# A change to a kernel

A Trainium2 kernel in Tile. Each change is traced through the code before it is run; then its result is given, and at the end why.

## The reference

~~~python
import jax, jax.numpy as jnp
from jax import lax
import numpy as np
D_MODEL = 1024
BATCH = 1
SEQ = 2048
DEPTH = 1
D_MIX = D_MODEL
D_CONV = D_MIX // 2
CONV_HEADS = 8
CONV_WIDTH = 3
D_POOL = D_MIX - D_CONV
POOL_WINDOWS = (2, 4, 8, 16)
N_POOL_GROUPS = len(POOL_WINDOWS)
D_POOL_GROUP = D_POOL // N_POOL_GROUPS
D_IN_PROJ = 3 * D_CONV + D_POOL
N_EXPERT_GROUPS = 4
EXPERTS_PER_GROUP = 8
N_EXPERTS = N_EXPERT_GROUPS * EXPERTS_PER_GROUP
TOP_K = 2
D_EXPERT = D_MODEL // 2
EXPERT_BLOCK = 128
D_PLE = 256
DEEPNORM_ALPHA = (2 * DEPTH) ** 0.25
DEEPNORM_BETA = (8 * DEPTH) ** -0.25
LN_EPS = 1e-5
kernel_name = "hybrid_conv_pool_hmoe_encoder"
def _layernorm(x, g, b):
    xf = x.astype(jnp.float32)
    mu = jnp.mean(xf, axis=-1, keepdims=True)
    var = jnp.mean(jnp.square(xf - mu), axis=-1, keepdims=True)
    y = (xf - mu) * lax.rsqrt(var + LN_EPS)
    return (y * g.astype(jnp.float32) + b.astype(jnp.float32)).astype(x.dtype)
def _centred_mean_minus_self(u, window):
    S = u.shape[1]
    left = window // 2
    right = window - 1 - left
    cs = jnp.cumsum(u, axis=1)
    cs0 = jnp.pad(cs, ((0, 0), (1, 0), (0, 0)))
    cs_ext = jnp.pad(cs0, ((0, 0), (left, right), (0, 0)), mode="edge")
    hi = cs_ext[:, window:window + S]
    lo = cs_ext[:, :S]
    t = jnp.arange(S)
    cnt = (jnp.minimum(t + right + 1, S) - jnp.maximum(t - left, 0)).astype(jnp.float32)
    return (hi - lo) / cnt[None, :, None] - u
def _hybrid_mixer(xn, w_in, b_in, conv_w, pool_w, pool_scale, w_o):
    B, S, _ = xn.shape
    z = xn @ w_in + b_in
    h = z[..., :D_CONV]
    gate_b = z[..., D_CONV:2 * D_CONV]
    gate_c = z[..., 2 * D_CONV:3 * D_CONV]
    u = z[..., 3 * D_CONV:]
    v = gate_c * h
    v = lax.conv_general_dilated(
        v, conv_w[:, None, :], window_strides=(1,), padding=((1, 1),),
        dimension_numbers=("NWC", "WIO", "NWC"), feature_group_count=D_CONV)
    y_conv = gate_b * v
    ug = u.astype(jnp.float32).reshape(B, S, N_POOL_GROUPS, D_POOL_GROUP)
    pooled = jnp.stack(
        [_centred_mean_minus_self(ug[:, :, g], w) for g, w in enumerate(POOL_WINDOWS)],
        axis=2).astype(xn.dtype)
    y_pool = jnp.einsum("bsgc,gcd->bsgd", pooled, pool_w).reshape(B, S, D_POOL) * pool_scale
    return jnp.concatenate([y_conv, y_pool], axis=-1) @ w_o
def _hierarchical_moe(xn, w_rg, b_rg, w_re, b_re, w1, w3, w2):
    B, S, D = xn.shape
    N = B * S
    xf = xn.reshape(N, D)
    x32 = xf.astype(jnp.float32)
    g_probs = jax.nn.softmax(x32 @ w_rg.astype(jnp.float32) + b_rg.astype(jnp.float32), axis=-1)
    g_sel = jnp.argmax(g_probs, axis=-1)
    g_w = jnp.take_along_axis(g_probs, g_sel[:, None], axis=1)[:, 0]
    e_logits = jnp.einsum("nd,gde->nge", x32, w_re.astype(jnp.float32)) + b_re.astype(jnp.float32)
    e_logits = jnp.take_along_axis(e_logits, g_sel[:, None, None], axis=1)[:, 0]
    top_val, top_idx = lax.top_k(e_logits, TOP_K)
    top_w = jax.nn.softmax(top_val, axis=-1) * g_w[:, None]
    expert_id = (g_sel[:, None] * EXPERTS_PER_GROUP + top_idx).reshape(-1).astype(jnp.int32)
    token_id = jnp.repeat(jnp.arange(N, dtype=jnp.int32), TOP_K)
    gate_w = top_w.reshape(-1)
    A = N * TOP_K
    n_slots = -(-(A + N_EXPERTS * (EXPERT_BLOCK - 1)) // EXPERT_BLOCK) * EXPERT_BLOCK
    n_blocks = n_slots // EXPERT_BLOCK
    order = jnp.argsort(expert_id)
    e_sorted = expert_id[order]
    counts = jnp.bincount(expert_id, length=N_EXPERTS).astype(jnp.int32)
    start = jnp.cumsum(counts) - counts
    padded = (counts + EXPERT_BLOCK - 1) // EXPERT_BLOCK * EXPERT_BLOCK
    padded_end = jnp.cumsum(padded)
    padded_start = padded_end - padded
    rank = jnp.arange(A, dtype=jnp.int32) - start[e_sorted]
    dest = padded_start[e_sorted] + rank
    slot_token = jnp.full((n_slots,), N, jnp.int32).at[dest].set(token_id[order])
    slot_w = jnp.zeros((n_slots,), jnp.float32).at[dest].set(gate_w[order])
    block_starts = jnp.arange(n_blocks, dtype=jnp.int32) * EXPERT_BLOCK
    block_expert = jnp.minimum(jnp.searchsorted(padded_end, block_starts, side="right"),
                               N_EXPERTS - 1).astype(jnp.int32)
    x_pad = jnp.concatenate([xf, jnp.zeros((1, D), xf.dtype)], axis=0)
    xs = x_pad[slot_token].reshape(n_blocks, EXPERT_BLOCK, D)
    def expert_block(args):
        xb, e = args
        hb = jax.nn.silu(xb @ w1[e]) * (xb @ w3[e])
        return hb @ w2[e]
    ys = lax.map(expert_block, (xs, block_expert)).reshape(n_slots, D)
    ys = ys * slot_w.astype(ys.dtype)[:, None]
    out = jax.ops.segment_sum(ys, slot_token, num_segments=N + 1)[:N]
    return out.reshape(B, S, D)
def setup_inputs(seed: int = 0) -> dict:
    key = jax.random.key(seed)
    ks = jax.random.split(key, 32)
    L, D = DEPTH, D_MODEL
    def nrm(k, shape, scale):
        return jax.random.normal(k, shape, jnp.float32) * scale
    return {
        "x": nrm(ks[0], (BATCH, SEQ, D), 1.0),
        "p": nrm(ks[1], (DEPTH, BATCH, SEQ, D_PLE), 1.0),
        "ln0_g": 1.0 + nrm(ks[2], (D,), 0.02),
        "ln0_b": nrm(ks[3], (D,), 0.02),
        "w_in": nrm(ks[4], (L, D, D_IN_PROJ), D ** -0.5),
        "b_in": nrm(ks[5], (L, D_IN_PROJ), 0.02),
        "conv_w": nrm(ks[6], (L, CONV_WIDTH, D_CONV), CONV_WIDTH ** -0.5),
        "pool_w": nrm(ks[7], (L, N_POOL_GROUPS, D_POOL_GROUP, D_POOL_GROUP), D_POOL_GROUP ** -0.5),
        "pool_scale": 1.0 + nrm(ks[8], (L, D_POOL), 0.02),
        "w_o": nrm(ks[9], (L, D_MIX, D), DEEPNORM_BETA * D_MIX ** -0.5),
        "ln1_g": 1.0 + nrm(ks[10], (L, D), 0.02),
        "ln1_b": nrm(ks[11], (L, D), 0.02),
        "w_router_group": nrm(ks[12], (L, D, N_EXPERT_GROUPS), D ** -0.5),
        "b_router_group": nrm(ks[13], (L, N_EXPERT_GROUPS), 0.01),
        "w_router_expert": nrm(ks[14], (L, N_EXPERT_GROUPS, D, EXPERTS_PER_GROUP), D ** -0.5),
        "b_router_expert": nrm(ks[15], (L, N_EXPERT_GROUPS, EXPERTS_PER_GROUP), 0.01),
        "w1": nrm(ks[16], (L, N_EXPERTS, D, D_EXPERT), D ** -0.5),
        "w3": nrm(ks[17], (L, N_EXPERTS, D, D_EXPERT), D ** -0.5),
        "w2": nrm(ks[18], (L, N_EXPERTS, D_EXPERT, D), DEEPNORM_BETA * D_EXPERT ** -0.5),
        "w_ple_gate": nrm(ks[19], (L, D, D), D ** -0.5),
        "b_ple_gate": nrm(ks[20], (L, D), 0.02),
        "w_ple_proj": nrm(ks[21], (L, D_PLE, D), DEEPNORM_BETA * D_PLE ** -0.5),
        "ln2_g": 1.0 + nrm(ks[22], (L, D), 0.02),
        "ln2_b": nrm(ks[23], (L, D), 0.02),
    }
def reference(x, p, ln0_g, ln0_b, w_in, b_in, conv_w, pool_w, pool_scale, w_o,
              ln1_g, ln1_b, w_router_group, b_router_group, w_router_expert,
              b_router_expert, w1, w3, w2, w_ple_gate, b_ple_gate, w_ple_proj,
              ln2_g, ln2_b):
    x = _layernorm(x, ln0_g, ln0_b)
    for i in range(DEPTH):
        mix = _hybrid_mixer(x, w_in[i], b_in[i], conv_w[i], pool_w[i], pool_scale[i], w_o[i])
        x = _layernorm(DEEPNORM_ALPHA * x + mix, ln1_g[i], ln1_b[i])
        ffn = _hierarchical_moe(x, w_router_group[i], b_router_group[i], w_router_expert[i],
                                b_router_expert[i], w1[i], w3[i], w2[i])
        ple = jax.nn.sigmoid(x @ w_ple_gate[i] + b_ple_gate[i]) * (p[i] @ w_ple_proj[i])
        x = _layernorm(DEEPNORM_ALPHA * x + ffn + ple, ln2_g[i], ln2_b[i])
    return x
_drawn_inputs = setup_inputs
def setup_inputs(seed=0):
    import zlib
    import numpy as np
    out = dict(_drawn_inputs(seed))
    spreads = {}
    factors = {'b_in': 14.907,
     'pool_scale': 16.711,
     'b_router_group': 26.774,
     'b_router_expert': 21.541,
     'b_ple_gate': 29.364,
     'ln2_g': 22.755,
     'ln2_b': 23.357,
     'ln0_b': 4.147}
    for name, (base, spread) in spreads.items():
        noise = np.random.default_rng([zlib.crc32(name.encode()), seed]).standard_normal(out[name].shape)
        drawn = base * np.exp(spread * noise) if base else spread * noise
        out[name] = __import__('jax').numpy.asarray(drawn.astype(out[name].dtype))
    for name, factor in factors.items():
        out[name] = (out[name] * factor).astype(out[name].dtype)
    return out
~~~

## The kernel

This version passes the check below. Parts that the changes do not touch are left out, as marked.

~~~python
from collections import deque
from contextlib import ExitStack
import concourse.bass as bass
import concourse.tile as tile
from concourse import mybir
from concourse._compat import with_exitstack
F32 = mybir.dt.float32
F32R = mybir.dt.float32r
BF = mybir.dt.bfloat16
I32 = mybir.dt.int32
AF = mybir.ActivationFunctionType
OP = mybir.AluOpType
AX = mybir.AxisListType
N = 2048
D = 1024
KD = D // 128
NT = N // 128
CH = 512
NCK = N // CH
EPS = 1e-5
ALPHA = 2.0 ** 0.25
NE = 32
NF, NR, NY = 26, 9, 12
NZ = 6
ZW = 544
CAPS = [320, 256] + [192] * 10 + [128] * 20
FULL = [c // 128 for c in CAPS]
HALF = [c % 128 // 64 for c in CAPS]
FCUM = [sum(FULL[:r]) for r in range(NE + 1)]
HCUM = [sum(HALF[:r]) for r in range(NE + 1)]
HROW = FCUM[NE] * 128
NB = FCUM[NE] + (HCUM[NE] + 1) // 2
def most_further_blocks():
    best = 0
    for m in range(1, NE + 1):
        need = [0] * m
        for r in range(m - 1, -1, -1):
            need[r] = max(CAPS[r] + 1, need[r + 1] if r + 1 < m else 0)
        left = 2 * N - sum(need)
        if left >= 0 and need[0] <= N:
            best = max(best, sum(-(-(need[r] - CAPS[r]) // 128) for r in range(m)) + left // 128 + m)
    return best
NOV = most_further_blocks()
def interleave(a, b):
    out = []
    for i, v in enumerate(a):
        out.append(v)
        out += b[i * len(b) // len(a):(i + 1) * len(b) // len(a)]
    return out
MANY = [r for r in range(NE) if CAPS[r] > 128]
ORDER = interleave(MANY, [r for r in range(NE) if CAPS[r] <= 128])
class Slots:
    def __init__(self, *parts):
        self.runs, n = [], 0
        for m in parts:
            self.runs.append((n, m))
            n += m
        self.age = {i: i - n for i in range(n)}
        self.clock = 0
        self.limit = 999
    def places(self, m, align, late):
        n = sum(n for _, n in self.runs)
        for first, size in self.runs:
            for i in range(first, first + size - m + 1, align):
                if (late or i + m <= self.limit) and all(i + j in self.age for j in range(m)):
                    packed = self.limit < n and m == 1 and i < self.limit
                    yield i < self.limit, -i if packed else max(self.age[i + j] for j in range(m)), i
    def get(self, m=1, align=1, late=False):
        best = min(self.places(m, align, late), default=None)
        assert best is not None, "no free slot"
        i = best[2]
        for j in range(m):
            del self.age[i + j]
        return i
    def has(self, m=1, align=1, late=False):
        return next(self.places(m, align, late), None) is not None
    def add(self, first, n):
        self.runs.append((first, n))
        for i in range(first, first + n):
            self.age[i] = self.clock
    def drop(self, first, n):
        self.runs.remove((first, n))
        for i in range(first, first + n):
            del self.age[i]
    def free(self, i, m=1):
        for j in range(m):
            assert i + j not in self.age
            self.clock += 1
            self.age[i + j] = self.clock
class Parts:
    def __init__(self):
        self.parts = []
    def add(self, view, first, n):
        self.parts.append((view, first, n))
    def __getitem__(self, key):
        p, q, *rest = key
        lo = q.start if isinstance(q, slice) else q
        for view, first, n in reversed(self.parts):
            if first <= lo < first + n:
                q = slice(lo - first, q.stop - first) if isinstance(q, slice) else lo - first
                return view[(p, q, *rest)]
        raise IndexError(lo)
class Background:
    def __init__(self):
        self.jobs = []
    def add(self, gen, rate=1.0):
        self.jobs.append([gen, rate, 0.0])
    def step(self):
        for job in list(self.jobs):
            job[2] += job[1]
            while job[2] >= 1.0:
                job[2] -= 1.0
                if next(job[0], DONE) is DONE:
                    self.jobs.remove(job)
                    break
    def forget(self, gen):
        self.jobs = [job for job in self.jobs if job[0] is not gen]
    def drain(self):
        while self.jobs:
            self.step()
DONE = object()
def wait(slots, m=1, align=1, keep=0, late=False):
    n = 0
    while len(slots.age) < m + keep or not slots.has(m, align, late):
        n += 1
        assert n < 10000, "no slot"
        yield
@with_exitstack
def hybrid_conv_pool_hmoe_encoder(ctx, tc, x, p, ln0_g, ln0_b, w_in, b_in, conv_w, pool_w, pool_scale,
# ... lines 130 to 132 left out
    consts = ctx.enter_context(tc.tile_pool(name="consts", bufs=1))
    psum = ctx.enter_context(tc.tile_pool(name="psum", bufs=1, space=bass.MemoryType.PSUM))
    FB, RB = Parts(), Parts()
    FB.add(consts.tile([128, NF, 1024], F32R, name="FB"), 0, NF)
    RB.add(consts.tile([128, NR, 1024], F32, name="RB"), 0, NR)
    region = tc.tile_pool(name="region", bufs=1)
    FB.add(region.__enter__().tile([128, NY, 1024], F32R, name="FY"), NF, NY)
    ZB = consts.tile([128, NZ, ZW], F32, name="ZB")
    PS = psum.tile([128, 8, 512], F32, name="PS")
    SF, SR, SZ, SP = Slots(NF, NY), Slots(NR), Slots(NZ), Slots(8)
    def dram(name, shape):
        return nc.dram_tensor(name, shape, F32, kind="Internal").ap()
# ... lines 145 to 147 left out
    yd = dram("yd", ((NB + NOV) * 128, D))
    def flat(ap, *shape):
        step, dims = 1, []
        for s in reversed(shape):
            dims.insert(0, [step, s])
            step *= s
        return bass.AP(tensor=ap.tensor, offset=ap.offset, ap=dims)
    xf, outf = flat(x, N, D), flat(out, N, D)
    win = flat(w_in, D, 2 * D)
    wof = flat(w_o, D, D)
    def mm3(o, ah, al, bh, bl, start, stop):
        nc.tensor.matmul(o, ah, bh, start=start, stop=False)
        nc.tensor.matmul(o, ah, bl, start=False, stop=False)
        nc.tensor.matmul(o, al, bh, start=False, stop=stop)
    def bcast(ap, n):
        return bass.AP(tensor=ap.tensor, offset=ap.offset, ap=[[0, 128], [1, n]])
    ident = consts.tile([128, 128], F32, name="ident")
# ... lines 165 to 168 left out
    nc.vector.tensor_scalar(ident, ioi, 0.0, None, op0=OP.is_equal)
    SZ.free(io)
    mhalf = consts.tile([128, 4], F32, name="mhalf")
    nc.gpsimd.memset(mhalf, -0.5)
    stats = consts.tile([128, 8, 12], F32, name="stats")
    mv = consts.tile([128, 8, 2], F32, name="mv")
    rstd = consts.tile([128, 8], F32, name="rstd")
    nbias = consts.tile([128, 8], F32, name="nbias")
    halo = consts.tile([128, 4, 19], F32, name="halo")
    colsT = consts.tile([128, 32], F32, name="colsT")
    inv = consts.tile([128, 4, 16], F32, name="inv")
# ... lines 180 to 188 left out
    def logits_wait():
        need("logits3")
        yield
    def run(gen):
        for _ in gen:
            bg.step()
    def ln_stats(v):
        s = turn[0] = (turn[0] + 1) % 8
        nc.vector.bn_stats(stats[:, s, 0:6], v[:, 0:512])
        nc.vector.bn_stats(stats[:, s, 6:12], v[:, 512:1024])
        nc.vector.bn_aggr(mv[:, s], stats[:, s])
        nc.gpsimd.tensor_scalar(rstd[:, s:s + 1], mv[:, s, 1:2], EPS, None, op0=OP.add)
        nc.gpsimd.tensor_tensor(rstd[:, s:s + 1], rstd[:, s:s + 1], mhalf[:, 0:1], op=OP.pow)
        return s
    def ln_apply(v, s, g, b):
        nc.vector.scalar_tensor_tensor(v, v, mv[:, s, 0:1], g, op0=OP.subtract, op1=OP.mult)
        nc.vector.scalar_tensor_tensor(v, v, rstd[:, s:s + 1], b, op0=OP.mult, op1=OP.add)
    def split(hi, lo, src, eng=nc.vector):
        nc.scalar.copy(hi, src)
        eng.tensor_sub(lo, src, hi)
    def transpose8(src):
        b = SP.get(2, 2)
        v = PS[:, b:b + 2].rearrange("p a (k t) -> p (a k) t", t=128)
        for k in range(KD):
            nc.tensor.transpose(v[:, k], src[:, k * 128:(k + 1) * 128], ident)
        return b, v
    gr0, br0 = SR.get(), SR.get()
    xin = {}
    def load_x(t):
        xin[t] = SR.get()
        nc.sync.dma_start(RB[:, xin[t]], xf[t * 128:(t + 1) * 128, :])
# ... lines 220 to 222 left out
        hi = SF.get(4)
        yield from wait(SF, 4)
        lo = SF.get(4)
# ... lines 226 to 228 left out
        def fin(t):
            q = t % 4
            nc.gpsimd.dma_start(x0d[t * 128:(t + 1) * 128, :], RB[:, xin[t]])
            yield from wait(SP, 2, 2)
            b, v = transpose8(RB[:, xin[t]])
            yield
            split(vh[:, :, q * 128:(q + 1) * 128], vl[:, :, q * 128:(q + 1) * 128], v)
            SP.free(b, 2)
            SR.free(xin.pop(t))
            yield
        ts = range(4 * c, 4 * c + 4)
# ... lines 240 to 276 left out
        last = c == 2 * s + 1
# ... lines 278 to 363 left out
        j, t0, n, ph, pl = pend.popleft()
# ... lines 365 to 404 left out
    def load_wo():
        for k in range(KD):
# ... lines 407 to 409 left out
            yield
            yield from wait(SF, late=True)
            hi = SF.get(late=True)
            yield from wait(SF, late=True)
            lo = SF.get(late=True)
            split(FB[:, hi], FB[:, lo], RB[:, r])
# ... lines 416 to 418 left out
    def after(n, gen):
        for _ in range(n):
            yield
        yield from gen
    zero_rows = list(range(HROW + HCUM[NE] * 64, (NB + NOV) * 128, 128))
    jobs = {}
    def start(name, gen, rate):
        jobs[name] = gen
        bg.add(gen, rate)
    def need(name):
        if name in jobs:
            gen = jobs.pop(name)
            n = 0
            while next(gen, DONE) is not DONE:
                n += 1
                if n > 40:
                    bg.step()
            bg.forget(gen)
# ... lines 437 to 490 left out
    brc = consts.tile([128, 1], F32, name="brc")
# ... lines 492 to 494 left out
    L = SR.get()
    LG = RB[:, L, :NT * 36].rearrange("p (t e) -> p t e", e=36)
    yT, xr = {}, {}
    def load_y(t):
# ... lines 499 to 506 left out
        yield
        yield from wait(SF, late=True)
        hi = SF.get(late=True)
        yield from wait(SF, late=True)
        lo = SF.get(late=True)
        split(FB[:, hi], FB[:, lo], RB[:, r])
# ... lines 513 to 516 left out
    def chunk_views(c):
        h, l = x1T[c]
        return [FB[:, q:q + 4].rearrange("p a (k t) -> p (a k) t", t=CH) for q in (h, l)]
# ... lines 520 to 538 left out
        while c not in x1T:
# ... lines 540 to 563 left out
    def router(c):
        vh, vl = chunk_views(c)
        b = SP.get()
        for k in range(KD):
            mm3(PS[:, b], wrhv[:, k], wrlv[:, k], vh[:, k], vl[:, k], k == 0, k == KD - 1)
            yield
        start(f"logits{c}", logits(c, b), 1.0)
# ... lines 571 to 584 left out
    def iota(name, shape, pattern, base=0, mult=0, dt=F32):
        v = consts.tile([128] + shape, dt, name=name)
        nc.gpsimd.iota(v, pattern=pattern, base=base, channel_multiplier=mult,
                       allow_small_or_imprecise_dtypes=True)
        return v
# ... lines 590 to 596 left out
    before = consts.tile([128, 128], BF, name="before")
    nc.vector.tensor_scalar(before, jpv, 0.0, None, op0=OP.is_gt)
    SZ.free(jp)
    ones = consts.tile([128, 128], BF, name="ones")
    nc.vector.memset(ones, 1.0)
    OH = consts.tile([128, 3, NT, NE], BF, name="OH")
    GW = consts.tile([128, 2, NT], F32, name="GW")
    SLF = consts.tile([128, 2, NT], F32, name="SLF")
    SLI = consts.tile([128, 2, NT], I32, name="SLI")
    BLK = consts.tile([128, 2, NT], F32, name="BLK")
    POS = consts.tile([128, 2, NT], F32, name="POS")
    TBI = consts.tile([128, NB], I32, name="TBI")
    TBH = consts.tile([64, NB - FCUM[NE]], I32, name="TBH")
    EOR = consts.tile([128, NE], I32, name="EOR")
    sm = RB[:, L, 576:736]
    e32 = RB[:, L, 576:896].rearrange("p (i e) -> p i e", e=NE)
    OEND = consts.tile([128, NE], F32, name="OEND")
    novi = consts.tile([128, 1], I32, name="novi")
    ctr = consts.tile([128, 1], F32, name="ctr")
    def first_max(dst, val, best, n):
        nc.vector.tensor_tensor(dst, val, best[:, :, None].to_broadcast([128, 4, n]), op=OP.is_ge)
        nc.vector.tensor_tensor(dst, dst, down[:, None, 8 - n:8].to_broadcast([128, 4, n]), op=OP.mult)
        nc.vector.tensor_reduce(best, dst, axis=AX.X, op=OP.max)
        nc.vector.tensor_tensor(dst, dst, best[:, :, None].to_broadcast([128, 4, n]), op=OP.is_equal)
    def expm(dst, tmp):
        nc.scalar.activation(dst, dst, AF.Tanh, scale=0.5)
        nc.vector.tensor_scalar(tmp, dst, -1.0, 1.0, op0=OP.mult, op1=OP.add)
        nc.vector.reciprocal(tmp, tmp)
        nc.vector.scalar_tensor_tensor(dst, dst, 1.0, tmp, op0=OP.add, op1=OP.mult)
    def route(c):
        T = slice(4 * c, 4 * c + 4)
# ... lines 628 to 655 left out
        nc.scalar.activation(d, d, AF.Tanh, scale=0.5)
# ... lines 657 to 666 left out
    def table(dst, rk, cum, shift, tmp):
        val = cum[shift:shift + NE]
        slope = [val[i + 1] - val[i] for i in range(NE - 1)]
        nc.vector.tensor_scalar(dst, rk, float(slope[0]), float(val[0]), op0=OP.mult, op1=OP.add)
        for i in range(1, NE - 1):
            if slope[i] != slope[i - 1]:
                nc.vector.tensor_scalar(tmp, rk, -float(i), 0.0, op0=OP.add, op1=OP.max)
                nc.vector.scalar_tensor_tensor(dst, tmp, float(slope[i] - slope[i - 1]), dst, op0=OP.mult, op1=OP.add)
    def dispatch():
        yield from wait(SP, 2, 2, keep=1)
        b0 = SP.get(2, 2)
        b1, b2 = SP.get(), b0 + 1
# ... lines 679 to 780 left out
        nc.vector.tensor_copy(TBH, PS[64:128, b2, FCUM[NE]:NB])
        SP.free(b2)
        yield
    w1f, w3f, w2f = flat(w1, NE, D, 512), flat(w3, NE, D, 512), flat(w2, NE, 512, D)
    wpg, wpp, pf = flat(w_pg, D, D), flat(w_pp, 256, D), flat(p, N, 256)
    wt = {}
    raws = deque()
    def expert_src(reg, i):
        if i < 8:
            f, k = (w1f, w3f)[i // 4], 2 * (i % 4)
            return f[bass.ds(reg, 1)][:, k * 128:(k + 2) * 128, :].rearrange("o (k p) f -> p (o k) f", p=128)
        return w2f[bass.ds(reg, 1)][:, (i - 8) * 128:(i - 7) * 128, :].rearrange("o p f -> p (o f)")
    def embed_src(i):
        h, q = divmod(i, 5)
        rows = wpg[2 * q * 128:(2 * q + 2) * 128] if q < 4 else wpp
        return rows[:, h * 512:(h + 1) * 512].rearrange("(k p) f -> p k f", p=128)
    def load_weights(items):
        regs = {}
        for kind, r, which in items:
            for i in which:
                while len(SR.age) <= rkeep[0] + rclaims[0] + (4 if (kind, r) == ("P", 3) else 0):
                    yield
                if kind == "A" and i == 0:
                    while not routed:
                        yield
                    regs[r] = nc.sync.value_load(EOR[0:1, r:r + 1], min_val=0, max_val=NE - 1)
                q = SR.get()
                nc.sync.dma_start(RB[:, q] if kind == "B" else RB[:, q].rearrange("p (k f) -> p k f", f=512),
                                  embed_src(i) if kind == "P" else expert_src(regs[r], i))
                raws.append((kind, r, i, q))
                yield
    def split_weights():
        while True:
            while not raws:
                yield
            while sum(i < SF.limit for i in SF.age) < 2 + claims[0]:
                yield
            while raws[0][:2] == ("P", 3) and not ended:
                yield
            kind, r, i, q = raws.popleft()
            hi, lo = SF.get(), SF.get()
            if kind == "P" and i % 5 == 4:
                nc.scalar.mul(FB[:, hi], RB[:, q], 0.5)
                nc.vector.scalar_tensor_tensor(FB[:, lo], RB[:, q], 0.5, FB[:, hi], op0=OP.mult, op1=OP.subtract)
            else:
                split(FB[:, hi], FB[:, lo], RB[:, q], nc.gpsimd if kind == "P" and r < 2 and i % 2 else nc.vector)
            SR.free(q)
            wt[kind, r, i] = (hi, lo)
            yield
    claims, rclaims = [0], [0]
    rkeep, routed, ended = [3], [], []
    def claimed(n):
        yield from wait(SF, keep=n - 1)
        claims[0] -= n
        return [SF.get() for _ in range(n)]
    def weight(kind, r):
        def get(i):
            n = 0
            while (kind, r, i) not in wt:
                bg.step()
                n += 1
                assert n < 10000, "weights"
            return wt.pop((kind, r, i))
        return get
    def take(slots, m=1, align=1):
        n = 0
        while not slots.has(m, align):
            bg.step()
            n += 1
            assert n < 10000, "no slot"
        return slots.get(m, align)
    based = dram("based", (N, D))
    base, xs, pT = {}, {}, {}
    def load_p(ts):
        n = 2 * len(ts)
        yield from wait(SR)
        r = SR.get()
        nc.sync.dma_start(RB[:, r, :n * 128].rearrange("p (q c) -> p q c", c=256),
                          pf[ts[0] * 128:(ts[-1] + 1) * 128, :].rearrange("(q p) c -> p q c", p=128))
        for _ in range(6):
            yield
        yield from wait(SP, 2, 2)
        b = SP.get(2, 2)
        v = PS[:, b:b + 2].rearrange("p a t -> p (a t)")[:, :n * 128]
        for k in range(n):
            nc.tensor.transpose(v[:, k * 128:(k + 1) * 128], RB[:, r, k * 128:(k + 1) * 128], ident)
        SR.free(r)
        yield
        hi, lo = yield from claimed(2)
        split(FB[:, hi, :n * 128], FB[:, lo, :n * 128], v)
        SP.free(b, 2)
        for i, t in enumerate(ts):
            pT[t] = (hi, lo, 2 * i, t == ts[-1])
        yield
    def load_x1(t, turned):
        yield from wait(SR)
        rclaims[0] -= 1
        base[t] = SR.get()
        nc.sync.dma_start(RB[:, base[t]], x1d[t * 128:(t + 1) * 128, :])
        for _ in range(6):
            yield
        if turned:
            yield from wait(SP, 2, 2)
            b, v = transpose8(RB[:, base[t]])
            yield
            xs[t] = yield from claimed(2)
            split(FB[:, xs[t][0]], FB[:, xs[t][1]], PS[:, b:b + 2].rearrange("p a t -> p (a t)"))
            SP.free(b, 2)
            yield
    def prepare(ts, turned):
        claims[0] += 2 * len(ts) * turned
        rclaims[0] += len(ts)
        for i in range(0, len(ts), 4):
            claims[0] += 2
            start(f"p{ts[i]}", load_p(ts[i:i + 4]), 1.0)
        start(f"x{ts[0]}", (v for t in ts for v in load_x1(t, turned)), 1.0)
    def lhs_chunk(t, k):
        c, q = divmod(t, 4)
        return [v[:, k, q * 128:(q + 1) * 128] for v in chunk_views(c)]
    def lhs_tile(t, k):
        return [FB[:, q, k * 128:(k + 1) * 128] for q in xs[t]]
    def embed(ts, lhs, w, done, halves=(0, 1)):
        for h in halves:
            cols = slice(h * 512, (h + 1) * 512)
            bs = {}
            for i in range(0, len(ts), 2):
                bs[ts[i]] = take(SP, 2, 2)
                bs[ts[i + 1]] = bs[ts[i]] + 1
            for i in range(4):
                wh, wl = w(5 * h + i)
                for j in range(2):
                    k = 2 * i + j
                    for t in ts:
                        mm3(PS[:, bs[t]], *lhs(t, k), FB[:, wh, j * 512:(j + 1) * 512],
                            FB[:, wl, j * 512:(j + 1) * 512], k == 0, k == KD - 1)
                        yield
                SF.free(wh)
                SF.free(wl)
            if h and ts[0] in xs:
                for t in ts:
                    for q in xs.pop(t):
                        SF.free(q)
            wh, wl = w(5 * h + 4)
            for i in range(0, len(ts), 4):
                need(f"p{ts[i]}")
            for t in ts:
                z = take(SZ)
                v = ZB[:, z, :512]
                nc.vector.tensor_add(v, PS[:, bs[t]], RB[:, bp, cols])
                SP.free(bs[t])
                nc.scalar.activation(v, v, AF.Tanh, scale=0.5)
                b = take(SP)
                ph, pl, o, last = pT[t]
                for k in range(2):
                    c = slice((o + k) * 128, (o + k + 1) * 128)
                    mm3(PS[:, b], FB[:, ph, c], FB[:, pl, c], FB[:, wh, k * 512:(k + 1) * 512],
                        FB[:, wl, k * 512:(k + 1) * 512], k == 0, k == 1)
                    yield
                nc.vector.scalar_tensor_tensor(v, v, 1.0, PS[:, b], op0=OP.add, op1=OP.mult)
                SP.free(b)
                need(f"x{ts[0]}")
                a = RB[:, base[t], cols]
                nc.vector.scalar_tensor_tensor(a, a, ALPHA, v, op0=OP.mult, op1=OP.add)
                SZ.free(z)
                if h:
                    pT.pop(t)
                    if last:
                        SF.free(ph)
                        SF.free(pl)
                    done(t)
            SF.free(wh)
            SF.free(wl)
    def base_done(t):
        nc.gpsimd.dma_start(based[t * 128:(t + 1) * 128, :], RB[:, base[t]])
        SR.free(base.pop(t))
    for name in ("y0", "y1"):
        start(name, load_y(int(name[1:])), 1.0)
    PRE, MID, END = ([10, 11], [12, 13, 14, 15]), [6, 7, 8, 9], [0, 1, 2, 3, 4, 5]
    items = [("P", 0, range(10)), ("P", 1, range(10))]
    for i, r in enumerate(ORDER):
        items.append(("A", r, range(8)))
        if i:
            items.append(("B", ORDER[i - 1], range(8, 12)))
        if i == NE // 2 - 1:
            items.append(("P", 2, range(5)))
        if i == NE // 2:
            items.append(("P", 2, range(5, 10)))
    items += [("B", ORDER[-1], range(8, 12)), ("P", 3, range(10))]
    groups = [[t] for t in range(NT - 2)] + [[NT - 2, NT - 1]]
    for ts in groups:
        for t in ts:
            need(f"y{t}")
        for t in range(ts[-1] + 1, min(NT, ts[-1] + 3)):
            if t not in yT and f"y{t}" not in jobs:
# ... lines 975 to 990 left out
    SF.limit = 999
    region.__exit__(None, None, None)
    late = ctx.enter_context(tc.tile_pool(name="late", bufs=1))
    RB.add(late.tile([128, NY, 1024], F32, name="RY"), NR, NY)
    SR.add(NR, NY)
    bp = SR.get()
# ... lines 997 to 1010 left out
    def last_route():
        yield from logits_wait()
        yield from route(3)
        yield from dispatch()
        SR.free(L)
# ... lines 1016 to 1027 left out
    def gather(n, idx, half):
# ... lines 1029 to 1032 left out
        nc.gpsimd.indirect_dma_start(out=v, out_offset=None, in_=x1d,
                                     in_offset=bass.IndirectOffsetOnAxis(ap=idx, axis=0))
# ... lines 1035 to 1057 left out
        yield
    def product(o, xs, k, wh, wl, start, stop):
        c = slice(k * 128, (k + 1) * 128)
        if len(xs) == 2:
            mm3(o, xs[0][:, c], xs[1][:, c], wh, wl, start, stop)
        else:
            nc.tensor.matmul(o, xs[0][:, c], wh, start=start, stop=False)
            nc.tensor.matmul(o, xs[0][:, c], wl, start=False, stop=stop)
    def stage1(ns, w):
        xs = {n: [FB[:, q] for q in xg[n]] for n in ns}
# ... lines 1068 to 1134 left out
        ws = {}
# ... lines 1136 to 1173 left out
    def start_gather(i):
        if i < NE:
            for m in members[ORDER[i]]:
                claims[0] += 1 if blocks[m][2] else 2
                start(f"g{m}", gather(m, blocks[m][0], blocks[m][2]), 1.0)
    def second(r):
        def dst(n):
            row = blocks[n][1]
            return yd[row:row + (64 if blocks[n][2] else 128), :]
        return stage2(members[r], weight("B", r), dst)
    claims[0] -= first
    start_gather(0)
    for i, r in enumerate(ORDER):
        for m in members[r]:
            need(f"g{m}")
        start_gather(i + 1)
        run(stage1(members[r], weight("A", r)))
        if i:
            run(second(ORDER[i - 1]))
        if i == NE // 2 - 2:
            prepare(MID, True)
        if i == NE // 2 - 1:
            need(f"x{MID[0]}")
            w = weight("P", 2)
            run(embed(MID, lhs_tile, w, base_done, (0,)))
        if i == NE // 2:
            run(embed(MID, lhs_tile, w, base_done, (1,)))
        if i == NE - 1:
            prepare(END, True)
    rkeep[0] = 4
    run(second(ORDER[-1]))
    load, cut = jobs.pop("load"), jobs.pop("split")
    bg.forget(load)
    bg.forget(cut)
    bg.drain()
    g2, b2 = SR.get(), SR.get()
    nc.scalar.dma_start(RB[:, g2], bcast(ln2_g, D))
    nc.scalar.dma_start(RB[:, b2], bcast(ln2_b, D))
    nov_n = nc.values_load(novi[0:1, 0:1], min_val=0, max_val=NOV)
    nc.vector.memset(ctr, 0.0)
    with tc.For_i(0, nov_n, 1) as it:
        z, zm = SZ.get(), SZ.get()
        at = ZB[:, zm, 0:2 * NT].rearrange("p (i t) -> p i t", t=NT)
        nc.vector.tensor_scalar(ZB[:, zm, 40:41], ctr, float(NB), None, op0=OP.add)
        nc.vector.tensor_scalar(at, BLK, ZB[:, zm, 40:41], None, op0=OP.is_equal)
        nc.vector.tensor_tensor(at, at, tok[:, None, :].to_broadcast([128, 2, NT]), op=OP.mult)
        b = SP.get()
        for q in range(2 * NT):
            i, t = divmod(q, NT)
            v = ZB[:, z, (q % 4) * 128:(q % 4) * 128 + 128]
            nc.vector.tensor_scalar(v, io, POS[:, i, t:t + 1], None, op0=OP.is_equal)
            nc.tensor.matmul(PS[:, b, 0:1], v, at[:, i, t:t + 1], start=q == 0, stop=q == 2 * NT - 1)
        idx = ZB[:, zm, 42:43].bitcast(I32)
        nc.vector.tensor_copy(idx, PS[:, b, 0:1])
# ... lines 1228 to 1234 left out
        def further(i):
            q = SR.get()
            dst = RB[:, q].rearrange("p (k f) -> p k f", f=512) if i < 8 else RB[:, q]
            nc.sync.dma_start(dst, expert_src(reg, i))
            hi, lo = SF.get(), SF.get()
            split(FB[:, hi], FB[:, lo], RB[:, q])
            SR.free(q)
            return hi, lo
        claims[0] += 2
        for _ in gather("o", idx, False):
            pass
        SZ.free(z)
        SZ.free(zm)
        for _ in stage1(["o"], further):
            pass
        for _ in stage2(["o"], further, lambda n: yd[bass.ds((it + NB) * 128, 128)]):
            pass
    start("load", load, 1.0)
    start("split", cut, 1.0)
    ended.append(True)
    claims[0] += 6
    rkeep[0] = 4
    yq = {}
    def fetch(ts):
        for t in ts:
            if t not in base:
                yield from wait(SR)
                base[t] = SR.get()
                nc.sync.dma_start(RB[:, base[t]], based[t * 128:(t + 1) * 128, :])
            for i in range(2):
                while not len(SR.age) > 1 and not (claims[0] and SF.has()):
                    yield
                pool, buf = (SR, RB) if len(SR.age) > 1 else (SF, FB)
                q = pool.get()
                claims[0] -= pool is SF
                y = buf[:, q] if pool is SR else buf[:, q].bitcast(F32)
                yq[t, i] = (pool, q, y)
                nc.gpsimd.indirect_dma_start(out=y, out_offset=None, in_=yd,
                                             in_offset=bass.IndirectOffsetOnAxis(ap=SLI[:, i, t:t + 1], axis=0))
                yield
            start(f"f{t}", finish(t), 1.0)
    def finish(t):
        for _ in range(6):
            yield
        while t in END and t not in embedded:
            yield
        a = RB[:, base[t]]
        s = turn[0] = (turn[0] + 1) % 8
        for i in range(2):
            pool, q, y = yq.pop((t, i))
            nc.vector.scalar_tensor_tensor(a, y, GW[:, i, t:t + 1], a, op0=OP.mult,
                                           op1=OP.add, **({"accum_out": nbias[:, s:s + 1]} if i else {}))
            pool.free(q)
            claims[0] += pool is SF
            yield
        nc.gpsimd.tensor_scalar(nbias[:, s:s + 1], nbias[:, s:s + 1], -1.0 / D, None, op0=OP.mult)
        yield from wait(SP, 2, 2)
        b = SP.get(2, 2)
        nc.scalar.activation(PS[:, b:b + 2].rearrange("p a t -> p (a t)"), a, AF.Square, bias=nbias[:, s:s + 1],
                             accum_out=rstd[:, s:s + 1])
        SP.free(b, 2)
        nc.gpsimd.tensor_scalar(rstd[:, s:s + 1], rstd[:, s:s + 1], 1.0 / D, EPS, op0=OP.mult, op1=OP.add)
        nc.gpsimd.tensor_tensor(rstd[:, s:s + 1], rstd[:, s:s + 1], mhalf[:, 0:1], op=OP.pow)
        nc.gpsimd.tensor_tensor(nbias[:, s:s + 1], nbias[:, s:s + 1], rstd[:, s:s + 1], op=OP.mult)
        yield
        nc.scalar.activation(a, a, AF.Identity, bias=nbias[:, s:s + 1], scale=rstd[:, s:s + 1])
        nc.vector.tensor_mul(a, a, RB[:, g2])
        nc.gpsimd.tensor_add(a, a, RB[:, b2])
        nc.sync.dma_start(outf[t * 128:(t + 1) * 128, :], a)
        SR.free(base.pop(t))
        yield
    embedded = []
    start("y", fetch([t for t in range(NT) if t not in END] + END), 1.0)
    run(embed(END, lhs_tile, weight("P", 3), embedded.append))
    bg.forget(jobs.pop("split"))
    bg.drain()
_INS = ["x", "p", "ln0_g", "ln0_b", "w_in", "b_in", "conv_w", "pool_w", "pool_scale", "w_o", "ln1_g", "ln1_b",
        "w_router_group", "b_router_group", "w_router_expert", "b_router_expert", "w1", "w3", "w2",
        "w_ple_gate", "b_ple_gate", "w_ple_proj", "ln2_g", "ln2_b"]
_OUTS = [((1, 2048, 1024), "float32")]
def build(nc, arrays):
    args = []
    for name in _INS:
        a = arrays[f"in_{name}_dram"]
        args.append(nc.dram_tensor(f"in_{name}_dram", a.shape, mybir.dt.from_np(a.dtype), kind="ExternalInput").ap())
    for i, (shape, dtype) in enumerate(_OUTS):
        args.append(nc.dram_tensor(f"out_{i}_dram", shape, F32, kind="ExternalOutput").ap())
    with tile.TileContext(nc) as tc:
        hybrid_conv_pool_hmoe_encoder(tc, *args)
def kernel(**inputs):
    import numpy as np
    import concourse.bacc as bacc
    from concourse.bass_utils import run_bass_kernel_spmd
    nc = bacc.Bacc("TRN2", target_bir_lowering=False, num_devices=1)
    arrays = {f"in_{n}_dram": np.ascontiguousarray(inputs[n]) for n in _INS}
    build(nc, arrays)
    r = run_bass_kernel_spmd(nc, [arrays], core_ids=[0])
    return r.results[0]["out_0_dram"]
~~~

## The check

Each version is built for the chip and then run in the instruction-level simulator with its race detector on. The run must end, and the outputs must be finite and agree with the reference within bounds. A version can fail by a data race, a semaphore race, a deadlock, NaN or inf, wrong values, a read of memory that it has not written, or a refusal by the build. The simulator fills memory that was never written with NaN and refuses most reads of bytes that still belong to an earlier tile. Tile gives a tile its slot at its first write; tiles of one tag take their slots in the order in which the code first writes them, while other ready work may be reordered; a deadlock over slots is found when the kernel is built.

## Change 1, to the kernel above

~~~diff
--- before.py
+++ after.py
@@ -798,7 +798,7 @@
         regs = {}
         for kind, r, which in items:
             for i in which:
-                while len(SR.age) <= rkeep[0] + rclaims[0] + (4 if (kind, r) == ("P", 3) else 0):
+                while len(SR.age) <= rkeep[0] + rclaims[0]:
                     yield
                 if kind == "A" and i == 0:
                     while not routed:
@@ -815,8 +815,6 @@
                 yield
             while sum(i < SF.limit for i in SF.age) < 2 + claims[0]:
                 yield
-            while raws[0][:2] == ("P", 3) and not ended:
-                yield
             kind, r, i, q = raws.popleft()
             hi, lo = SF.get(), SF.get()
             if kind == "P" and i % 5 == 4:
@@ -828,7 +826,7 @@
             wt[kind, r, i] = (hi, lo)
             yield
     claims, rclaims = [0], [0]
-    rkeep, routed, ended = [3], [], []
+    rkeep, routed = [3], []
     def claimed(n):
         yield from wait(SF, keep=n - 1)
         claims[0] -= n
@@ -852,25 +850,23 @@
     based = dram("based", (N, D))
     base, xs, pT = {}, {}, {}
     def load_p(ts):
-        n = 2 * len(ts)
         yield from wait(SR)
         r = SR.get()
-        nc.sync.dma_start(RB[:, r, :n * 128].rearrange("p (q c) -> p q c", c=256),
-                          pf[ts[0] * 128:(ts[-1] + 1) * 128, :].rearrange("(q p) c -> p q c", p=128))
+        nc.sync.dma_start(RB[:, r, :512].rearrange("p (q c) -> p q c", c=256),
+                          pf[ts[0] * 128:(ts[1] + 1) * 128, :].rearrange("(q p) c -> p q c", p=128))
         for _ in range(6):
             yield
-        yield from wait(SP, 2, 2)
-        b = SP.get(2, 2)
-        v = PS[:, b:b + 2].rearrange("p a t -> p (a t)")[:, :n * 128]
-        for k in range(n):
-            nc.tensor.transpose(v[:, k * 128:(k + 1) * 128], RB[:, r, k * 128:(k + 1) * 128], ident)
+        yield from wait(SP)
+        b = SP.get()
+        for k in range(4):
+            nc.tensor.transpose(PS[:, b, k * 128:(k + 1) * 128], RB[:, r, k * 128:(k + 1) * 128], ident)
         SR.free(r)
         yield
-        hi, lo = yield from claimed(2)
-        split(FB[:, hi, :n * 128], FB[:, lo, :n * 128], v)
-        SP.free(b, 2)
+        q, = yield from claimed(1)
+        split(FB[:, q, :512], FB[:, q, 512:], PS[:, b])
+        SP.free(b)
         for i, t in enumerate(ts):
-            pT[t] = (hi, lo, 2 * i, t == ts[-1])
+            pT[t] = (q, 2 * i)
         yield
     def load_x1(t, turned):
         yield from wait(SR)
@@ -888,11 +884,11 @@
             SP.free(b, 2)
             yield
     def prepare(ts, turned):
+        for i in range(0, len(ts), 2):
+            claims[0] += 1
+            start(f"p{ts[i]}", load_p(ts[i:i + 2]), 1.0)
         claims[0] += 2 * len(ts) * turned
         rclaims[0] += len(ts)
-        for i in range(0, len(ts), 4):
-            claims[0] += 2
-            start(f"p{ts[i]}", load_p(ts[i:i + 4]), 1.0)
         start(f"x{ts[0]}", (v for t in ts for v in load_x1(t, turned)), 1.0)
     def lhs_chunk(t, k):
         c, q = divmod(t, 4)
@@ -921,21 +917,15 @@
                     for q in xs.pop(t):
                         SF.free(q)
             wh, wl = w(5 * h + 4)
-            for i in range(0, len(ts), 4):
-                need(f"p{ts[i]}")
             for t in ts:
                 z = take(SZ)
                 v = ZB[:, z, :512]
                 nc.vector.tensor_add(v, PS[:, bs[t]], RB[:, bp, cols])
                 SP.free(bs[t])
                 nc.scalar.activation(v, v, AF.Tanh, scale=0.5)
+                need(f"p{t}")
                 b = take(SP)
-                ph, pl, o, last = pT[t]
-                for k in range(2):
-                    c = slice((o + k) * 128, (o + k + 1) * 128)
-                    mm3(PS[:, b], FB[:, ph, c], FB[:, pl, c], FB[:, wh, k * 512:(k + 1) * 512],
-                        FB[:, wl, k * 512:(k + 1) * 512], k == 0, k == 1)
-                    yield
+                yield from embed_product(t, PS[:, b], wh, wl)
                 nc.vector.scalar_tensor_tensor(v, v, 1.0, PS[:, b], op0=OP.add, op1=OP.mult)
                 SP.free(b)
                 need(f"x{ts[0]}")
@@ -943,13 +933,47 @@
                 nc.vector.scalar_tensor_tensor(a, a, ALPHA, v, op0=OP.mult, op1=OP.add)
                 SZ.free(z)
                 if h:
-                    pT.pop(t)
-                    if last:
-                        SF.free(ph)
-                        SF.free(pl)
+                    release_p(t)
                     done(t)
             SF.free(wh)
             SF.free(wl)
+    def embed_product(t, o, wh, wl):
+        q, i = pT[t]
+        for k in range(2):
+            c = (i + k) * 128
+            mm3(o, FB[:, q, c:c + 128], FB[:, q, 512 + c:640 + c], FB[:, wh, k * 512:(k + 1) * 512],
+                FB[:, wl, k * 512:(k + 1) * 512], k == 0, k == 1)
+            yield
+    def release_p(t):
+        q, i = pT.pop(t)
+        if i:
+            SF.free(q)
+    def embed_tile(t, ws):
+        need(f"x{t}")
+        b = take(SP, 2, 2)
+        for k in range(KD):
+            for h in range(2):
+                wh, wl = (FB[:, q, k % 2 * 512:(k % 2 + 1) * 512] for q in ws[5 * h + k // 2])
+                mm3(PS[:, b + h], *lhs_tile(t, k), wh, wl, k == 0, k == KD - 1)
+                yield
+        for q in xs.pop(t):
+            SF.free(q)
+        need(f"p{t}")
+        for h in range(2):
+            cols = slice(h * 512, (h + 1) * 512)
+            z = take(SZ)
+            v = ZB[:, z, :512]
+            nc.vector.tensor_add(v, PS[:, b + h], RB[:, bp, cols])
+            SP.free(b + h)
+            nc.scalar.activation(v, v, AF.Tanh, scale=0.5)
+            m = take(SP)
+            yield from embed_product(t, PS[:, m], *ws[5 * h + 4])
+            nc.vector.scalar_tensor_tensor(v, v, 1.0, PS[:, m], op0=OP.add, op1=OP.mult)
+            SP.free(m)
+            a = RB[:, base[t], cols]
+            nc.vector.scalar_tensor_tensor(a, a, ALPHA, v, op0=OP.mult, op1=OP.add)
+            SZ.free(z)
+        release_p(t)
     def base_done(t):
         nc.gpsimd.dma_start(based[t * 128:(t + 1) * 128, :], RB[:, base[t]])
         SR.free(base.pop(t))
@@ -1198,14 +1222,14 @@
             run(embed(MID, lhs_tile, w, base_done, (0,)))
         if i == NE // 2:
             run(embed(MID, lhs_tile, w, base_done, (1,)))
-        if i == NE - 1:
-            prepare(END, True)
     rkeep[0] = 4
+    claims[0] += 7
     run(second(ORDER[-1]))
     load, cut = jobs.pop("load"), jobs.pop("split")
     bg.forget(load)
     bg.forget(cut)
     bg.drain()
+    claims[0] -= 7
     g2, b2 = SR.get(), SR.get()
     nc.scalar.dma_start(RB[:, g2], bcast(ln2_g, D))
     nc.scalar.dma_start(RB[:, b2], bcast(ln2_b, D))
@@ -1251,25 +1275,17 @@
             pass
     start("load", load, 1.0)
     start("split", cut, 1.0)
-    ended.append(True)
-    claims[0] += 6
-    rkeep[0] = 4
     yq = {}
     def fetch(ts):
         for t in ts:
-            if t not in base:
+            if t not in END:
                 yield from wait(SR)
                 base[t] = SR.get()
                 nc.sync.dma_start(RB[:, base[t]], based[t * 128:(t + 1) * 128, :])
             for i in range(2):
-                while not len(SR.age) > 1 and not (claims[0] and SF.has()):
-                    yield
-                pool, buf = (SR, RB) if len(SR.age) > 1 else (SF, FB)
-                q = pool.get()
-                claims[0] -= pool is SF
-                y = buf[:, q] if pool is SR else buf[:, q].bitcast(F32)
-                yq[t, i] = (pool, q, y)
-                nc.gpsimd.indirect_dma_start(out=y, out_offset=None, in_=yd,
+                yield from wait(SR)
+                yq[t, i] = SR.get()
+                nc.gpsimd.indirect_dma_start(out=RB[:, yq[t, i]], out_offset=None, in_=yd,
                                              in_offset=bass.IndirectOffsetOnAxis(ap=SLI[:, i, t:t + 1], axis=0))
                 yield
             start(f"f{t}", finish(t), 1.0)
@@ -1281,31 +1297,47 @@
         a = RB[:, base[t]]
         s = turn[0] = (turn[0] + 1) % 8
         for i in range(2):
-            pool, q, y = yq.pop((t, i))
-            nc.vector.scalar_tensor_tensor(a, y, GW[:, i, t:t + 1], a, op0=OP.mult,
+            nc.vector.scalar_tensor_tensor(a, RB[:, yq[t, i]], GW[:, i, t:t + 1], a, op0=OP.mult,
                                            op1=OP.add, **({"accum_out": nbias[:, s:s + 1]} if i else {}))
-            pool.free(q)
-            claims[0] += pool is SF
+            if i == 0:
+                SR.free(yq.pop((t, 0)))
             yield
         nc.gpsimd.tensor_scalar(nbias[:, s:s + 1], nbias[:, s:s + 1], -1.0 / D, None, op0=OP.mult)
-        yield from wait(SP, 2, 2)
-        b = SP.get(2, 2)
-        nc.scalar.activation(PS[:, b:b + 2].rearrange("p a t -> p (a t)"), a, AF.Square, bias=nbias[:, s:s + 1],
-                             accum_out=rstd[:, s:s + 1])
-        SP.free(b, 2)
+        q = yq.pop((t, 1))
+        nc.scalar.activation(RB[:, q], a, AF.Square, bias=nbias[:, s:s + 1], accum_out=rstd[:, s:s + 1])
+        SR.free(q)
         nc.gpsimd.tensor_scalar(rstd[:, s:s + 1], rstd[:, s:s + 1], 1.0 / D, EPS, op0=OP.mult, op1=OP.add)
         nc.gpsimd.tensor_tensor(rstd[:, s:s + 1], rstd[:, s:s + 1], mhalf[:, 0:1], op=OP.pow)
         nc.gpsimd.tensor_tensor(nbias[:, s:s + 1], nbias[:, s:s + 1], rstd[:, s:s + 1], op=OP.mult)
         yield
         nc.scalar.activation(a, a, AF.Identity, bias=nbias[:, s:s + 1], scale=rstd[:, s:s + 1])
         nc.vector.tensor_mul(a, a, RB[:, g2])
-        nc.gpsimd.tensor_add(a, a, RB[:, b2])
+        (nc.gpsimd if t % 2 else nc.vector).tensor_add(a, a, RB[:, b2])
         nc.sync.dma_start(outf[t * 128:(t + 1) * 128, :], a)
         SR.free(base.pop(t))
         yield
     embedded = []
-    start("y", fetch([t for t in range(NT) if t not in END] + END), 1.0)
-    run(embed(END, lhs_tile, weight("P", 3), embedded.append))
+    rest = [t for t in range(NT) if t not in END]
+    tail = [v for n, t in enumerate(END) for v in rest[(2 * n + 1 if n else 0):2 * n + 3] + [t]]
+    tail += [t for t in rest if t not in tail]
+    start("y", fetch(tail), 1.0)
+    def prepare_tile(i):
+        if i < len(END):
+            t = END[i]
+            if i % 2 == 0:
+                claims[0] += 1
+                start(f"p{t}", load_p(END[i:i + 2]), 1.0)
+            claims[0] += 2
+            rclaims[0] += 1
+            start(f"x{t}", load_x1(t, True), 1.0)
+    prepare_tile(0)
+    w = weight("P", 3)
+    ws = [w(i) for i in range(10)]
+    prepare_tile(1)
+    for i, t in enumerate(END):
+        run(embed_tile(t, ws))
+        embedded.append(t)
+        prepare_tile(i + 2)
     bg.forget(jobs.pop("split"))
     bg.drain()
 _INS = ["x", "p", "ln0_g", "ln0_b", "w_in", "b_in", "conv_w", "pool_w", "pool_scale", "w_o", "ln1_g", "ln1_b",
~~~

### Trace

1. Hunks in order.
- `load_weights`: the extra SR reserve of 4 for ("P",3) goes.
- `split_weights`: the `ended` gate goes, so P3 weights may be split into FB before the `For_i` loop.
- `load_p`: two tiles per job, one PSUM bank, one FB slot with hi in `:512` and lo in `512:`; `pT[t] = (q, 2*i)`.
- `prepare`: p jobs in pairs, `claims += 1` each.
- `embed`: `need(f"p{t}")` per tile; new `embed_product`, `release_p`, `embed_tile`.
- `prepare(END, True)` goes; `claims[0] += 7` before the last `second`, `-= 7` after the drain.
- `claims += 6` and the second `rkeep = 4` go.
- `fetch`: base is loaded only `if t not in END`; y slots come only from SR.
- `finish`: Square scratch moves from PSUM to `RB[:, q]`; the add alternates engines.
- Tail: new order `tail`, `prepare_tile`, all ten P3 weight pairs held in `ws`.

2. `load_p` shapes. `RB[:, r, :512]` as (q=2, c=256) matches 256 rows of `pf`. Column block k = 2q + half. Four 128-column fp32 transposes fill one bank of 512 and nothing accumulates. The Trainium skill, "PSUM — Partial Sum Buffer", states that four transposes packed into one bank are fine for that reason. `split` runs `nc.scalar.copy` from `PS[:, b]` into `FB[:, q, :512]`, then `tensor_sub(lo, src, hi)` with one PSUM input and one SBUF input. Both are legal, and the outputs are disjoint halves of slot q.

3. `embed_product` indices. Tile 0 has i=0: c = 0, 128, lo at 512:640 and 640:768. Tile 1 has i=2: c = 256, 384, lo at 768:896 and 896:1024. All of these bytes are written by the split. `release_p` frees q on the second tile, after the first was popped. Every printed group (2, 4, 4, 6 tiles) is even.

4. Is `pT[t]` set for a second tile, which has no job of its own name? `need("p7")` is a no-op, but `need("p6")` ran one trip earlier and set both. The same holds for END: `embed_tile(0)` needs p0, which sets `pT[1]`. On h=1 the entries persist until `release_p`. The calls for PRE are left out.

5. `embed_tile` values. `ws[5*h + k//2]` with column half `k % 2` follows `embed_src`: q = k//2 holds row blocks 2q and 2q+1. Banks b and b+1 each carry one group, with `start` at k=0, so neither clears the other's bits. `b + h` is freed one bank at a time, after the `tensor_add` that reads it. `m = take(SP)` may return that bank; all accesses are to the tile `PS`, and Tile orders them.

6. Square into `RB[:, q]`. Slot `yq[t,1]` is read by the vector op at i=1, then overwritten by the activation and freed after it is traced. This is a write-after-read on one tracked tile. The `accum_out` operand is unchanged.

7. SF count. After `SF.limit = 999` and `region.__exit__`, the FY bytes go to RY, which leaves NF = 26 FB slots; the line dropping the FY run is left out. `ws` takes 20 slots and never frees them, leaving 6.
- `prepare_tile(0)`: claims 3, so the split needs 5 free. With p0 and x0 holding 3 slots, the last split sees 26 − 3 − 18 = 5 ≥ 2 free and leaves 3.
- If those jobs have not yet claimed, 8 ≥ 5 holds.
- `prepare_tile(1)` takes 2, leaving 1.
- `embed_tile(0)` frees 2, leaving 3; `prepare_tile(2)` takes exactly 3.
- `embed_tile(1)` frees 2 + 1; x3 takes 2.
- The pattern repeats through tile 5. It is tight but fits.

8. The overflow body. Before `For_i` the split leaves at least 2 + 7 − 2 = 7 free, and the last `second` frees its B weights on top. Seven matches a gather pair, a weight pair and hidden slots; `stage1` and `stage2` are partly left out. P3 weights split early sit in slots the body never gets, so they survive the loop.

9. SR count. There are 21 slots, less bp, g2 and b2, so 18. The loader takes a slot only when more than 4 + rclaims are free. Raws not yet split are held across the loop. The body's `further` needs one slot at a time, and g2 and b2 take two of the four or more left free.

10. Tail order: 6,7,8,0,9,10,1,11,12,2,13,14,3,15,4,5. For n=4 `rest[9:11]` = [15], and for n=5 the slice is empty, so every tile appears once. Could `fetch` starve SR? It takes slots with no reserve, but `finish` of a non-END tile waits only on yields and frees 3. END tiles waiting on `embedded` hold two y slots each, at most 12, plus bases.
- Worst case: fetch runs far ahead while the ten weights are awaited. One `w(i)` costs a few `bg.step` calls, and fetch advances one gather per step, 32 steps for the whole tail.
- With all 12 held, 6 remain for base[0], p0's raw and the loader. The loader needs more than 4 free, and base[0] leaves 5. That passes only narrowly.
- The likelier course has P3 raws already loaded before the loop, since the reserve is gone. Fetch is then throttled by `wait(SR)`, and each split frees a slot.
- While x0 and p0 compete for a slot, `wait(SR)` is served once finishes 6, 7 and 8 free theirs.
- A trace-time "no slot" assertion is possible but is not shown by the count.

11. `finish(t)` for END reads `base[t]` only after `t in embedded`. By then `need(f"x{t}")` has loaded x1 and `embed_tile` has updated both halves. Non-END bases come from `based`, written by `base_done` through a DRAM tensor whose handling is unchanged.

12. Statistics slot. `s` rotates over 8 and is held for about four yields. END finishes are released one per `embed_tile` (20 steps), and the others start two or more steps apart, so fewer than eight overlap. The last `embedded.append(5)` is followed by `bg.forget(split)` and `bg.drain()`. The loader is exhausted by then, so the drain ends.

13. `nc.vector.tensor_add(a, a, RB[:, b2])`: both SBUF inputs start at partition 0, so the quadrant hazard does not arise. It follows `tensor_mul` on the same bytes, and Tile inserts that wait.

14. Weighing. No index, bank or ordering fault follows from the printed lines. The remaining risk is trace-time slot exhaustion in SF (step 7, zero slack) or SR (step 10), which would be a build refusal. The riskiest new data access is `FB[:, q, 512 + c:640 + c]`, closed by `split(FB[:, q, :512], FB[:, q, 512:], PS[:, b])`. The version is expected to pass.

Verdict before the run: it passes the check (chance of passing: 66 in 100).

### Result

The version passed the check.

## Why change 1 passed

A near version produced NaN or inf:

~~~text
NonfiniteError: based has 131072 nan elements, 100%
~~~

From that version to this one:

~~~diff
--- before.py
+++ after.py
@@ -1279,5 +1279,5 @@
     def fetch(ts):
         for t in ts:
-            if t not in base:
+            if t not in END:
                 yield from wait(SR)
                 base[t] = SR.get()
~~~

The fragile place is the base load in `fetch`. In the printed lines, rows of `based` are written only by `base_done`, and END tiles 0 to 5 never pass through it. Their base comes from `load_x1`, is updated in place by `embed_tile` and goes straight to `finish`. The rule comes from the code: `fetch` may read `based` only for tiles outside END. `if t not in END:` states that whatever the order of the background jobs.

The near version keeps `if t not in base:`. In the kernel before the change that test was safe: `prepare(END, True)` started at `i == NE - 1`, and `bg.drain()` finished the job before `fetch` began, so all six tiles were in `base`.

Now `prepare_tile` starts them late: tile 1 only after all ten `ws` pairs exist, and tiles 2 to 5 one per `embed_tile` of 20 steps. Meanwhile `fetch` walks `tail` (6, 7, 8, 0, 9, 10, 1, ...) at two steps per tile when SR has room. It reaches an END tile not yet in `base` and reads `based[t * 128:(t + 1) * 128, :]`, which was never written.

The message fits: 128 × 1024 = 131072 elements, all NaN, one tile's rows. It does not name the tile, which is likely 1 or later. The chip was not run.

The trace in hindsight. Step 11 came closest to deciding the case: END bases come from `load_x1` and the others from `based`. It did not ask what `if t not in END` prevents, and step 14 named the `FB[:, q, 512 + c:640 + c]` read as the riskiest access instead. The counts hold: the tail order, 20 steps per `embed_tile`, 26 − 20 = 6 FB slots, 21 − 3 = 18 SR slots. The pass settles the slot doubts of steps 7 and 10: no "no slot" assertion fired. Steps 4, 7, 9 and 11 rested on left-out lines (the PRE calls, the dropped FY run, earlier SR frees). Step 8's "Seven matches" was a guess, and its bound of 7 free slots follows only for splits traced after `claims[0] += 7`.

To carry over. When a change delays the job that fills a trace-time table, recheck every `not in` test on that table that picks a fallback load. Confirm that the fallback's DRAM rows are written for every index that can now reach it.
